# A change to a kernel

A Trainium2 kernel in raw Bass. Each change is traced through the code before it is run; then its result is given, and at the end why.

## The inputs

From the reference program:

~~~python
D_MODEL = 1024
BATCH = 1
SEQ = 2048
DEPTH = 2
DEC_BATCH = 1
DEC_SEQ = 32
PAST_LEN = 2048
CHUNK = 64
Q_BLOCK = 128
HEAD_DIM = 64
D_MIX = D_MODEL
A_WIDTH = D_MIX // 2
A_HEADS = A_WIDTH // HEAD_DIM
A_KV_HEADS = A_HEADS // 4
A_GROUP = A_HEADS // A_KV_HEADS
IDX_HEADS = A_HEADS
IDX_DIM = HEAD_DIM
IDX_W_SCALE = (IDX_HEADS * IDX_DIM) ** -0.5
TOPK_MAX = 256
B_WIDTH = D_MIX // 4
B_HEADS = B_WIDTH // HEAD_DIM
C_WIDTH = D_MIX // 4
C_HEADS = C_WIDTH // HEAD_DIM
ROPE_THETA = 10000.0
EPS = 1e-6
_SIZES = (A_WIDTH, A_KV_HEADS * HEAD_DIM, A_KV_HEADS * HEAD_DIM, A_WIDTH,
          IDX_HEADS * IDX_DIM, IDX_DIM, IDX_HEADS,
          B_WIDTH, B_WIDTH, B_WIDTH, B_WIDTH,
          C_WIDTH, C_WIDTH, C_WIDTH, C_WIDTH)
SPLIT_IDX = tuple(int(s) for s in np.cumsum(_SIZES)[:-1])
N_IN = int(sum(_SIZES))
kernel_name = 'hymba_dsa_hgrn2_retention_stream_step'
_drawn_inputs = setup_inputs
def setup_inputs(seed: int = 0) -> dict:
    key = jax.random.key(seed)
    ks = jax.random.split(key, 16)
    nrm = jax.random.normal
    f32 = jnp.float32
    return {
        'x_prompt': nrm(ks[0], (BATCH, SEQ, D_MODEL), f32),
        'x_sample': nrm(ks[1], (DEC_BATCH, DEC_SEQ, D_MODEL), f32),
        'cache_k': nrm(ks[2], (DEPTH, DEC_BATCH, PAST_LEN, A_KV_HEADS, HEAD_DIM), f32),
        'cache_v': nrm(ks[3], (DEPTH, DEC_BATCH, PAST_LEN, A_KV_HEADS, HEAD_DIM), f32),
        'cache_idx_k': nrm(ks[4], (DEPTH, DEC_BATCH, PAST_LEN, IDX_DIM), f32),
        'state_hgrn': 0.5 * nrm(ks[5], (DEPTH, DEC_BATCH, B_HEADS, HEAD_DIM, HEAD_DIM), f32),
        'state_ret': 4.0 * nrm(ks[6], (DEPTH, DEC_BATCH, C_HEADS, HEAD_DIM, HEAD_DIM), f32),
        'norm_g': 1.0 + 0.02 * nrm(ks[7], (DEPTH, D_MODEL), f32),
        'w_in': nrm(ks[8], (DEPTH, D_MODEL, N_IN), f32) * (D_MODEL ** -0.5),
        'q_norm_g': 1.0 + 0.02 * nrm(ks[9], (DEPTH, HEAD_DIM), f32),
        'k_norm_g': 1.0 + 0.02 * nrm(ks[10], (DEPTH, HEAD_DIM), f32),
        'hgrn_lb_logits': 0.5 * nrm(ks[11], (DEPTH, B_WIDTH), f32),
        'hgrn_norm_g': 1.0 + 0.02 * nrm(ks[12], (DEPTH, HEAD_DIM), f32),
        'ret_norm_g': 1.0 + 0.02 * nrm(ks[13], (DEPTH, HEAD_DIM), f32),
        'w_out': nrm(ks[14], (DEPTH, D_MIX, D_MODEL), f32) * (D_MIX ** -0.5),
    }
def setup_inputs(seed=0):
    import zlib
    import numpy as np
    out = dict(_drawn_inputs(seed))
    spreads = {}
    factors = {'q_norm_g': 27.395, 'hgrn_norm_g': 7.044, 'ret_norm_g': 6.365}
    for name, (base, spread) in spreads.items():
        noise = np.random.default_rng([zlib.crc32(name.encode()), seed]).standard_normal(out[name].shape)
        drawn = base * np.exp(spread * noise) if base else spread * noise
        out[name] = __import__('jax').numpy.asarray(drawn.astype(out[name].dtype))
    for name, factor in factors.items():
        out[name] = (out[name] * factor).astype(out[name].dtype)
    return out
~~~

## The kernel

This version passes the check below. Parts that the changes do not touch are left out, as marked.

~~~python
from contextlib import ExitStack
import numpy as np
import concourse.bass as bass
from concourse import mybir
F32 = mybir.dt.float32
BF16 = mybir.dt.bfloat16
F16 = mybir.dt.float16
I32 = mybir.dt.int32
ALU = mybir.AluOpType
ACT = mybir.ActivationFunctionType
AX_X = mybir.AxisListType.X
P = 128
HD = 64
HALF = HD // 2
CHUNK = 64
A_HEADS, KV_HEADS = 8, 2
GRP = A_HEADS // KV_HEADS
EPS = 1e-6
IDX_W_SCALE = (A_HEADS * HD) ** -0.5
WIN = 32
NIT = 24
ACT_COUNTS = 0.45
BIG = 1e30
W_SCALE = 1024.0
# ... lines 25 to 31 stand in the diff
GOFF = {n: sum(w for _, w in GROUPS[:i]) for i, (n, _) in enumerate(GROUPS)}
N_IN = sum(w for _, w in GROUPS)
NG = len(GROUPS)
PJ_BANKS = 4
AX_BANKS = 3
CHAINS = 2
PIECE = 512
ACT_G = {"bqf": 1, "big": 2, "cvg": 3, "aq": 4, "ag": 5}
DVE_G = {"big": 1, "cqk": 2, "cvg": 3, "iq": 4, "kvi": 5, "aq": 6, "ag": 7}
DVE_STEPS = 49
class Steps:
    def __init__(self, eng, sem, base=0):
        self.eng, self.sem, self.base, self.n = eng, sem, base, 0
    def __call__(self, ins):
        self.n += 1
        ins.then_inc(self.sem, 1)
        self.eng.wait_ge(self.sem, self.base + self.n)
def build(nc, xin, cache_k, cache_v, cache_i, st_h, st_r, norm_g, w_in, q_g, k_g, lb_logits, h_g, r_g, w_out,
          c_rope, c_ident, c_causal, c_dmat, c_lrow, c_ksc, c_gt, c_bmask, c_pow,
          xs, k_p, v_p, ik_p, hg_p, rt_p, k_s, v_s, ik_s, hg_s, rt_s):
    DEPTH, D = w_in.shape[0], w_out.shape[3]
    DC = D // P
    SEQ = k_p.shape[1]
    TS = k_s.shape[1]
    PAST = cache_k.shape[2]
    NB = SEQ // P
    NPB = PAST // P
    K_P, K_S = min(256, SEQ // 4), min(256, (PAST + TS) // 4)
    NBLK = NB + 1
    def scratch(name, shape, dt=F32):
        return nc.dram_tensor(name, shape, dt, kind="Internal").ap()
    k16_d = scratch("k16_d", [2, P, SEQ + TS], F16)
    ik16_d = scratch("ik16_d", [2, P, SEQ + TS], F16)
    q16_d, iq16_d = scratch("q16_d", [NBLK, P, 8 * P], F16), scratch("iq16_d", [NBLK, P, 8 * P], F16)
    iw_d, y_d = scratch("iw_d", [NBLK, P, 8]), scratch("y_d", [NBLK, P, D])
    def rows(b):
        return (b * P, P) if b < NB else (SEQ, TS)
    def rows_in(l, r0, T):
        return xs[l, r0:r0 + T, :] if l else xin[r0:r0 + T, :]
    def recurrent_half(l, sem):
        with ExitStack() as ctx:
            def sb(name, shape, dt=F32):
                return ctx.enter_context(nc.sbuf_tensor(f"{name}_{l}", shape, dt))
            wh, wl = sb("w_in_hi", [P, DC * N_IN], F16), sb("w_in_lo", [P, DC * N_IN], F16)
# ... lines 76 to 83 left out
            ng = sb("ng", [P, DC])
# ... lines 85 to 88 left out
            hTh, hTl = sb("hTh", [P, 2, DC, P], F16), sb("hTl", [P, 2, DC, P], F16)
# ... lines 90 to 127 left out
            trh = [t[:].bitcast(F16).rearrange("p (c t) -> p c t", c=DC) for t in TR]
            attv = ATT[:].rearrange("p (c t) -> p c t", c=4)
            consts, states_in, x_in = sem("consts"), sem("states_in"), sem("x_in")
            w_stage_in = [sem(f"w_stage_in{i}") for i in range((W_STAGES + len(SPARE) * DC) // 2)]
            w_hi_ok, w_lo_ok = sem("w_hi_ok"), [sem(f"w_lo_ok{g}") for g in range(NG)]
            chunks = [(g, c) for g in range(NG) for c in range(DC)]
            prep, gains, w_scaled = sem("prep"), sem("gains"), sem("w_scaled")
            x_sq, x_ms, x_rs, xh_ok, xl_ok, xT_ok, hTh_ok, hTl_ok = (sem(n) for n in (
                "x_sq", "x_ms", "x_rs", "xh_ok", "xl_ok", "xT_ok", "hTh_ok", "hTl_ok"))
            proj, act_read, dve_read = sem("proj"), sem("act_read"), sem("dve_read")
            bqfT_ok, bq_copied, ef_ok, f_ok, lf_ok, b_ok, eb_ok, kt_ok, hq_ok = (sem(n) for n in (
                "bqfT_ok", "bq_copied", "ef_ok", "f_ok", "lf_ok", "b_ok", "eb_ok", "kt_ok", "hq_ok"))
            k2t_ok, k2_ok, atth_ok, atth_m = (sem(n) for n in ("k2t_ok", "k2_ok", "atth_ok", "atth_m"))
            rpc_ok, cqkT_ok, cqkT_c, cqs_ok, attr_ok, attr_m = (sem(n) for n in (
                "rpc_ok", "cqkT_ok", "cqkT_c", "cqs_ok", "attr_ok", "attr_m"))
            oh_ok, or_ok, sqo_ok, msoh, rsoh, sh_ok, yb_ok = (sem(n) for n in (
                "oh_ok", "or_ok", "sqo_ok", "msoh", "rsoh", "sh_ok", "yb_ok"))
            rpi_ok, iqT_ok, iqh_ok, iql_ok = sem("rpi_ok"), sem("iqT_ok"), sem("iqh_ok"), sem("iql_ok")
            sqk_ok, msk, rsk_ok, ki_ok, kh_ok, kl_ok, kiT_ok, kiT_c, av_ok = (sem(n) for n in (
                "sqk_ok", "msk", "rsk_ok", "ki_ok", "kh_ok", "kl_ok", "kiT_ok", "kiT_c", "av_ok"))
            sqa_ok, msa, rsa_ok, aq_ok, aqT_ok, qh_ok, ql_ok = (sem(n) for n in (
                "sqa_ok", "msa", "rsa_ok", "aq_ok", "aqT_ok", "qh_ok", "ql_ok"))
            dve_step, even_heads = sem("dve_step"), sem("even_heads")
            st_q, st_iq, st_ki, st_k, st_v, st_y, st_st = (sem(n) for n in (
                "st_q", "st_iq", "st_ki", "st_k", "st_v", "st_y", "st_st"))
            own = list(range(W_STAGES))
            six, seven = (list(range(W_STAGES + DC * i, W_STAGES + DC * i + DC)) for i in range(2))
            stage_of = six + seven + own + six[:4] + six[4:] + seven[:4] + seven[4:] + own + seven[:4] + seven[4:] + own + seven[:4] + own + own
            def weights(g, c, half):
                n0, wd = DC * GOFF[GROUPS[g][0]] + c * GROUPS[g][1], GROUPS[g][1]
                return half[:, n0:n0 + wd]
            def stage(i):
                u, wd = stage_of[i], GROUPS[chunks[i][0]][1]
                if u < W_STAGES:
                    return wst[:, u, 0:wd]
                g, k = SPARE[(u - W_STAGES) // DC], (u - W_STAGES) % DC
                n0 = (DC * GOFF[GROUPS[g][0]]) // 2 + 512 * (k % (DC // 2))
                half = wh if k < DC // 2 else wl
                return half[:].bitcast(F32)[:, n0:n0 + wd]
            def arrived(i):
                return w_stage_in[stage_of[i] // 2], 16 * sum(stage_of[j] // 2 == stage_of[i] // 2 for j in range((i | 1) + 1))
            def last_in(u, i):
                return max((j for j in range(i) if stage_of[j] == u), default=None)
            def staged_over(g):
# ... lines 172 to 178 stand in the diff
            def wait(eng, s, value):
                if isinstance(value, int) and value <= 0:
                    return
                eng.wait_ge(s, value)
            block = ctx.enter_context(nc.Block())
            @block.sync
            def _(sp):
                def load_x(b):
                    r0, T = rows(b)
                    sp.dma_start(x[0:T, :], rows_in(l, r0, T)).then_inc(x_in, 16)
                def store_pairs(dst, b, T, hi, lo, done):
                    for half, src in enumerate((hi, lo)):
                        for kv in range(2):
                            sp.dma_start(dst[b, half * HD:(half + 1) * HD, kv * 4 * T:(kv + 1) * 4 * T],
                                         src[kv * HD:(kv + 1) * HD, :, 0:T]).then_inc(done, 16)
                load_x(0)
                sp.dma_start(ng[:], norm_g[l, :, :]).then_inc(gains, 16)
                for i, (g, c) in enumerate(chunks):
                    if i == DC:
                        for d, s in ((rope[:], c_rope[:, :, :]), (causal[:], c_causal[:, :]), (dmat[:], c_dmat[:, :, :]),
                                     (lrow[:], c_lrow[:, :, :]), (ksc[:], c_ksc[:, :, :]), (gt[:], c_gt[:, :, :]),
                                     (bmask[:], c_bmask[:, :]), (qg[:], q_g[l, :, :]), (kg[:], k_g[l, :, :]),
                                     (hg[:], h_g[l, :, :]), (rg[:], r_g[l, :, :])):
                            sp.dma_start(d, s).then_inc(consts, 16)
                    before = last_in(stage_of[i], i)
                    if before is not None:
                        sp.wait_ge(*low_done(before))
                    sp.dma_start(stage(i), weights(g, c, w_in[l])).then_inc(arrived(i)[0], 16)
                for b in range(NBLK):
                    if b >= 1:
                        sp.wait_ge(ql_ok, b)
                        store_pairs(q16_d, b - 1, P, qh, ql, st_q)
                    r0, T = rows(b)
                    dst_k, dst_v, dst_i = (k_p, v_p, ik_p) if b < NB else (k_s, v_s, ik_s)
                    o0 = r0 if b < NB else 0
                    if b == NB:
                        sp.wait_ge(sh_ok, 2 * NB)
                        for j in range(4):
                            sp.dma_start(hg_p[l, j, :, :], head_square(S2, j)).then_inc(st_st, 16)
                            sp.dma_start(rt_p[l, j, :, :], head_square(R2, j)).then_inc(st_st, 16)
                        sp.wait_ge(st_st, 8 * 16)
# ... lines 220 to 257 left out
            def _(pe):
                mm = nc.tensor.matmul
                def transposes(dst, src, T):
                    for c, s in enumerate(src):
                        last = nc.tensor.transpose(dst[:, c, 0:T], s, ident[0:T, 0:T])
                    return last
                def x_transposes(t):
                    for bank, src in enumerate((xh, xl)):
                        pe.wait_ge(xh_ok if bank == 0 else xl_ok, t + 1)
                        wait(pe, kiT_c if bank == 0 else iql_ok, t)
                        for k in range(DC):
                            last = nc.tensor.transpose(trh[bank][:, k, :], src[:, k * P:(k + 1) * P], identh[:])
                        last.then_inc(xT_ok, 1)
                def project(t, T, par, n, c0=0, c1=DC):
# ... lines 272 to 282 left out
                    if isinstance(t, int) and t == 0:
                        pe.wait_ge(w_lo_ok[g], DC)
                    out = PJ[g % PJ_BANKS][0:T, 0:wd]
                    for c in range(c0, c1):
                        mm(out, hTh[:, par, c, 0:T], weights(g, c, wh), start=(c == 0), stop=False)
                        mm(out, hTh[:, par, c, 0:T], weights(g, c, wl), start=False, stop=False)
                        last = mm(out, hTl[:, par, c, 0:T], weights(g, c, wh), start=False, stop=(c == DC - 1))
                    if c1 == DC:
                        last.then_inc(proj, 1)
                def block_of(t, T, par):
# ... lines 293 to 342 left out
                    transposes(trv[1], [qrp[0:T, c * P:(c + 1) * P] for c in range(4)], T).then_inc(iqT_ok, 1)
                    pe.wait_ge(attr_m, t + 1)
                    pe.wait_ge(sh_ok, 2 * t + 1)
                    pe.wait_ge(yb_ok, 2 * t + 1)
                    recurrence(T, cqs, R2, attr, cv, cks, or_ok)
                    project(t, T, par, "ag", 0, 3)
                    pe.wait_ge(kl_ok, t + 1)
                    for c, s in enumerate((akh[:, 0:P], akh[:, P:2 * P], akl[:, 0:P], akl[:, P:2 * P])):
                        last = nc.tensor.transpose(trh[0][:, c, 0:T], s[0:T, :], identh[0:T, 0:T])
                    last.then_inc(kiT_ok, 1)
                    project(t, T, par, "ag", 3, 5)
                    if T == P:
                        x_transposes(t + 1)
                    project(t, T, par, "ag", 5, DC)
                def query_transposes(t, T):
                    pe.wait_ge(aq_ok, t + 1)
                    transposes(attv, [qrp[0:T, c * P:(c + 1) * P] for c in range(4)], T).then_inc(aqT_ok, 1)
                def recurrence(T, q, state, att, v, kend, done):
                    for p in range(2):
                        mm(OU[0:T, p * P:(p + 1) * P], q[:, p, 0:T], state[:, p, :], start=(p == 0), stop=False)
                    for h in range(4):
                        mm(OU[0:T, h * HD:(h + 1) * HD], att[0:T, h, 0:T], v[0:T, h * HD:(h + 1) * HD],
                           start=False, stop=(h == 3))
                    for p in range(2):
                        ke = kend[0:T, p, :] if len(kend.shape) == 3 else kend[0:T, p * P:(p + 1) * P]
                        last = mm(OU[:, 256 + p * P:256 + (p + 1) * P], ke, v[0:T, p * P:(p + 1) * P], start=True, stop=True)
                    last.then_inc(done, 1)
                pe.wait_ge(prep, 1)
                x_transposes(0)
                block_of(0, P, 0)
                if NB > 2:
                    with pe.Fori(1, NB - 1, 2) as t:
                        block_of(t, P, 1)
                        block_of(t + 1, P, 0)
                block_of(NB - 1, P, 1)
                block_of(NB, TS, 0)
                query_transposes(NB, TS)
            @block.scalar
            def _(act):
                A = nc.scalar.activation
                def split_weights(g0, g1):
# ... lines 384 to 391 stand in the diff
                    A(xh[:].bitcast(BF16), x[:], ACT.Square, accum_out=ssx[:]).then_inc(x_sq, 1)
                def x_high(t):
                    act.wait_ge(x_rs, t + 1)
                    A(xh[:], x[:], ACT.Copy, scale=rsx[:, 0:1]).then_inc(xh_ok, 1)
                def hT_high(t, par):
                    act.wait_ge(xT_ok, 2 * t + 1)
                    A(hTh[:, par], trh[0], ACT.Copy).then_inc(hTh_ok, 1)
                def read_proj(t, n):
                    act.wait_ge(proj, t * NG + GI[n] + 1)
                def block_of(t, T, par):
                    pj = {n: PJ[GI[n] % PJ_BANKS] for n in GI}
                    read_proj(t, "bqf")
                    wait(act, bqfT_ok, t)
                    A(bqf[0:T, :, :], pj["bqf"][0:T, :].rearrange("p (c n) -> p c n", c=4), ACT.Copy, scale=UNSCALE).then_inc(act_read, 1)
                    if isinstance(t, int) and t == 0:
                        split_weights(2, 3)
                    if not isinstance(t, int) or t > 0:
                        query_high(t - 1, P)
                    read_proj(t, "big")
                    wait(act, oh_ok, t)
                    A(bi[0:T, :], pj["big"][0:T, 0:256], ACT.Copy, scale=UNSCALE)
                    wait(act, yb_ok, 2 * t)
                    A(gb[0:T, :], pj["big"][0:T, 256:512], ACT.Tanh, scale=UNSCALE / 2).then_inc(act_read, 1)
                    act.wait_ge(bqfT_ok, t + 1)
                    A(ef[:, :, 0:T], trv[0][:, 2:4, 0:T], ACT.Exp, scale=-1.0).then_inc(ef_ok, 1)
                    A(bqT[:, :, 0:T], trv[0][:, 0:2, 0:T], ACT.Copy).then_inc(bq_copied, 1)
                    if isinstance(t, int) and t == 0:
                        split_weights(3, 4)
                    act.wait_ge(f_ok, t + 1)
                    A(fT[:, :, 0:T], fT[:, :, 0:T], ACT.Ln).then_inc(lf_ok, 1)
                    act.wait_ge(b_ok, t + 1)
                    wait(act, kt_ok, t)
                    wait(act, atth_ok, t)
                    A(qe[:, :, 0:T], bT[:, :, 0:T], ACT.Exp).then_inc(eb_ok, 1)
                    if T > WIN:
                        A(qw[:, :, WIN:T], qw[:, :, WIN:T], ACT.Exp).then_inc(eb_ok, 1)
                    else:
                        A(qw[:, :, 0:T], bT[:, :, 0:T], ACT.Exp).then_inc(eb_ok, 1)
                    for p in range(2):
                        A(k2T[:, p, 0:T], bT[:, p, 0:T], ACT.Exp, scale=-1.0, bias=bT[:, p, T - 1:T])
                        for i in range(T // WIN):
# ... lines 433 to 435 left out
                    if isinstance(t, int) and t == 0:
                        split_weights(4, 6)
# ... lines 438 to 447 left out
                    if isinstance(t, int) and t == 0:
                        split_weights(6, 8)
# ... lines 450 to 468 left out
                    A(iqh[:, :, 0:T], trv[1][:, :, 0:T], ACT.Copy).then_inc(iqh_ok, 1)
                    act.wait_ge(ki_ok, t + 1)
                    A(akh[0:T, :], aki[0:T, :], ACT.Copy).then_inc(kh_ok, 1)
                    act.wait_ge(or_ok, t + 1)
                    act.wait_ge(msoh, 2 * t + 1)
                    A(sqo[0:T, :], OU[0:T, 0:256], ACT.Square).then_inc(sqo_ok, 1)
                    act.wait_ge(kiT_ok, t + 1)
                    wait(act, st_ki, 64 * t)
                    A(kiT[:, :, 0:T], trh[0][:, 0:4, 0:T], ACT.Copy).then_inc(kiT_c, 1)
                    if T == P:
                        hT_high(t + 1, 1 - par)
                    read_proj(t, "ag")
                    wait(act, st_y, 48 * t)
                    A(ga[0:T, :], pj["ag"][0:T, :], ACT.Tanh, scale=UNSCALE / 2).then_inc(act_read, 1)
                def query_high(t, T):
                    act.wait_ge(aqT_ok, t + 1)
                    wait(act, st_q, 64 * t)
                    A(qh[:, :, 0:T], attv[:, :, 0:T], ACT.Copy).then_inc(qh_ok, 1)
                act.wait_ge(prep, 1)
                x_squares(0)
                x_high(0)
                split_weights(0, 1)
                hT_high(0, 0)
                split_weights(1, 2)
                block_of(0, P, 0)
                if NB > 2:
                    with act.Fori(1, NB - 1, 2) as t:
                        block_of(t, P, 1)
                        block_of(t + 1, P, 0)
                block_of(NB - 1, P, 1)
                block_of(NB, TS, 0)
                query_high(NB, TS)
            @block.gpsimd
            def _(pool):
                def rsqrt(src_ok, done, out, in_, value):
                    pool.wait_ge(src_ok, value)
                    nc.gpsimd.tensor_tensor(out, in_, mhalf[0:in_.shape[0], 0:in_.shape[1]], ALU.pow).then_inc(done, 1)
                def block_of(t, T):
                    if T == P:
                        rsqrt(x_ms, x_rs, rsx[:], ssx[:], t + 2)
                    rsqrt(msoh, rsoh, rso[0:T, 0, :], sso[0:T, 0, :], 2 * t + 1)
# ... lines 510 to 527 stand in the diff
                        block_of(t, P)
                block_of(NB, TS)
            @block.vector
            def _(dve):
                V = nc.vector
                def bc(ap, shape, axis):
                    return ap.unsqueeze(axis).broadcast_to(shape)
                def mean_square(step, ss, sq, n, done, width=HD):
                    step(V.tensor_reduce(ss, sq.rearrange("p (h d) -> p h d", h=n), AX_X, ALU.add))
                    V.tensor_scalar(ss, ss, 1.0 / width, EPS, ALU.mult, ALU.add).then_inc(done, 1)
                def rotate(step, t, T, src, dst, nh, read=(), done=()):
                    cos, sin = rope[0:T, t, 0:HALF], rope[0:T, t, HALF:HD]
                    s3 = src.rearrange("p (g d) -> p g d", d=HALF)
                    s4 = src.rearrange("p (h g d) -> p h g d", g=2, d=HALF)
                    d4 = dst.rearrange("p (h g d) -> p h g d", g=2, d=HALF)
                    a, b = rt1[0:T, 0:nh * HD], rt2[0:T, 0:nh * HD]
                    a3 = a.rearrange("p (g d) -> p g d", d=HALF)
                    a4 = a.rearrange("p (h g d) -> p h g d", g=2, d=HALF)
                    b4 = b.rearrange("p (h g d) -> p h g d", g=2, d=HALF)
                    step(V.tensor_tensor(a3, s3, bc(cos, [T, 2 * nh, HALF], 1), ALU.mult))
                    step(V.tensor_tensor(b4[:, :, 0, :], s4[:, :, 1, :], bc(sin, [T, nh, HALF], 1), ALU.mult))
                    step(V.tensor_tensor(b4[:, :, 1, :], s4[:, :, 0, :], bc(sin, [T, nh, HALF], 1), ALU.mult), *read)
                    step(V.tensor_tensor(d4[:, :, 0, :], a4[:, :, 0, :], b4[:, :, 0, :], ALU.subtract))
                    step(V.tensor_tensor(d4[:, :, 1, :], a4[:, :, 1, :], b4[:, :, 1, :], ALU.add), *done)
                def state_update(step, state, decay, done, value):
                    u = OU[:, 256:512].rearrange("p (c n) -> p c n", c=2)
                    ut3 = ut.rearrange("p (c n) -> p c n", c=2)
                    step(V.tensor_tensor(ut3, u, bc(bmask[:], [P, 2, P], 1), ALU.mult))
                    for p in range(2):
                        step(V.scalar_tensor_tensor(out=state[:, p, :], in0=state[:, p, :], scalar=decay[:, p:p + 1],
                                                    in1=ut3[:, p, :], op0=ALU.mult, op1=ALU.add),
                             *((done, value) if p == 1 else ()))
                def block_of(t, T, par):
                    base = t * DVE_STEPS if isinstance(t, int) else dve.snap(t * DVE_STEPS)
                    n = [0]
                    def step(ins, done=None, value=None):
                        if done is not None:
                            ins.then_inc(done, 1)
                            dve.wait_ge(done, value)
                            return
                        n[0] += 1
                        ins.then_inc(dve_step, 1)
                        dve.wait_ge(dve_step, base + n[0])
                    def was_read(group):
                        return dve_read, t * len(DVE_G) + DVE_G[group]
                    kind = 0 if T == P else 1
                    nw = T // WIN
                    pj = {g: PJ[GI[g] % PJ_BANKS] for g in GI}
                    def read_proj(g):
                        dve.wait_ge(proj, t * NG + GI[g] + 1)
                    def gate(out, x, group):
                        step(V.scalar_tensor_tensor(out=out, in0=out, scalar=1.0, in1=x, op0=ALU.add, op1=ALU.mult),
                             *was_read(group))
                    first = isinstance(t, int) and t == 0
                    if not isinstance(t, int) or t > 0:
                        query_low(t - 1, P)
                    dve.wait_ge(ef_ok, t + 1)
                    fv = fT[:, :, 0:T]
                    step(V.tensor_scalar(ef[:, :, 0:T], ef[:, :, 0:T], 1.0, None, ALU.add))
                    step(V.reciprocal(ef[:, :, 0:T], ef[:, :, 0:T]))
                    for p in range(2):
                        step(V.tensor_scalar(fT[:, p, 0:T], ef[:, p, 0:T], lbl[:, 1, p:p + 1], lbl[:, 0, p:p + 1],
# ... lines 590 to 595 stand in the diff
                    gb3, gc3 = (g[0:T, :].rearrange("p (h d) -> p h d", h=4) for g in (gb, gc))
                    step(V.tensor_tensor(gb3, gb3, bc(hg[0:T, :], h3, 1), ALU.mult))
                    dve.wait_ge(lf_ok, t + 1)
                    for p in range(2):
                        step(V.tensor_tensor_scan(bT[:, p, 0:T], ones[:, 0:T], fT[:, p, 0:T], 0.0, ALU.mult, ALU.add),
                             *((b_ok, t + 1) if nw == 1 and p == 1 else ()))
                    for p in range(2):
                        if nw > 1:
                            if p == 0:
                                wait(dve, atth_ok, t)
                            step(V.tensor_tensor(qw[:, p, WIN:T].rearrange("p (w s) -> p w s", s=WIN),
                                                 bT[:, p, WIN:T].rearrange("p (w s) -> p w s", s=WIN),
                                                 bT[:, p, WIN - 1:T - 1:WIN].unsqueeze(2).broadcast_to([P, nw - 1, WIN]),
                                                 ALU.subtract), *((b_ok, t + 1) if p == 1 else ()))
                    dve.wait_ge(eb_ok, 2 * t + 2)
                    step(V.tensor_tensor(qe[:, :, 0:T], qe[:, :, 0:T], bqT[:, :, 0:T], ALU.mult))
                    if nw > 1:
                        step(V.tensor_tensor(qw[:, :, WIN:T], qw[:, :, WIN:T], bqT[:, :, WIN:T], ALU.mult))
                    dve.wait_ge(kt_ok, t + 1)
                    for p in range(2):
# ... lines 616 to 621 stand in the diff
                    rotate(step, t, T, pj["cqk"][0:T, :], rpc[0:T, :], 8, was_read("cqk"))
                    step(V.tensor_tensor(cks[0:T, :].rearrange("p (h d) -> p h d", h=4),
                                         rpc[0:T, 256:512].rearrange("p (h d) -> p h d", h=4),
                                         ksc[0:T, kind, :].unsqueeze(2).broadcast_to(h3), ALU.mult), rpc_ok, t + 1)
                    dve.wait_ge(act_read, t * len(ACT_G) + ACT_G["cvg"])
                    gate(gc[0:T, :], pj["cvg"][0:T, 256:512], "cvg")
                    step(V.tensor_tensor(gc3, gc3, bc(rg[0:T, :], h3, 1), ALU.mult))
                    dve.wait_ge(cqkT_c, t + 1)
                    step(V.tensor_tensor(cqs[:, :, 0:T], trv[1][:, 0:2, 0:T], lrow[:, :, 0:T], ALU.mult), cqs_ok, t + 1)
                    dve.wait_ge(atth_ok, t + 1)
                    attp = ATT[:].rearrange("p (h t) -> p h t", h=4)
                    for i in range(nw):
                        m = (i + 1) * WIN
                        tw = slice(i * WIN, m)
                        step(V.tensor_tensor(atth[0:m, :, tw], attp[0:m, :, tw], bc(causal[0:m, tw], [m, 4, WIN], 1), ALU.mult),
                             *((atth_m, t + 1) if i == nw - 1 else ()))
                    if first:
                        split_weights(6, 8)
                    if T == P:
                        x_mean_square(t + 1)
                    read_proj("iq")
                    wait(dve, aqT_ok, t)
                    rotate(step, t, T, pj["iq"][0:T, :], qrp[0:T, :], 8, was_read("iq"), (rpi_ok, t + 1))
                    def mixer_out(j, state, decay, y, gate):
                        dve.wait_ge(sqo_ok, 2 * t + 1 + j)
                        mean_square(step, sso[0:T, j, :], sqo[0:T, :], 4, msoh)
                        state_update(step, state, decay, sh_ok, 2 * t + 1 + j)
                        dve.wait_ge(rsoh, 2 * t + 1 + j)
                        wait(dve, st_y, 48 * t)
                        y3 = y[0:T, :].rearrange("p (h d) -> p h d", h=4)
                        o3 = OU[0:T, 0:256].rearrange("p (h d) -> p h d", h=4)
                        step(V.tensor_tensor(y3, o3, rso[0:T, j, :].unsqueeze(2).broadcast_to(h3), ALU.mult))
                        step(V.tensor_tensor(y[0:T, :], y[0:T, :], gate[0:T, :], ALU.mult), yb_ok, 2 * t + 1 + j)
                    mixer_out(0, S2, elast, yb, gb)
                    dve.wait_ge(attr_ok, t + 1)
                    step(V.tensor_tensor(attr[0:T, :, 0:T], attp[0:T, :, 0:T], dmat[0:T, :, 0:T], ALU.mult), attr_m, t + 1)
                    kvi = pj["kvi"]
                    read_proj("kvi")
                    dve.wait_ge(sqk_ok, t + 1)
                    mean_square(step, ssk[0:T, :], sqk[0:T, :], 2, msk)
                    wait(dve, kiT_ok, t)
# ... lines 663 to 667 left out
                    step(V.tensor_tensor(k3, kvi[0:T, 0:P].rearrange("p (h d) -> p h d", h=2),
                                         rsk[0:T, :].unsqueeze(2).broadcast_to([T, 2, HD]), ALU.mult), *was_read("kvi"))
                    step(V.tensor_tensor(k3, k3, bc(kg[0:T, :], [T, 2, HD], 1), ALU.mult))
                    rotate(step, t, T, sqk[0:T, :], ak[0:T, :], 2, (), (ki_ok, t + 1))
                    dve.wait_ge(kh_ok, t + 1)
                    V.tensor_tensor(akl[0:T, :], aki[0:T, :], akh[0:T, :], ALU.subtract).then_inc(kl_ok, 1)
                    if T == P:
                        x_low(t + 1)
                    dve.wait_ge(act_read, t * len(ACT_G) + ACT_G["aq"])
                    mean_square(step, ssa[0:T, :], sqa[0:T, :], 8, msa)
                    dve.wait_ge(iqh_ok, t + 1)
                    V.tensor_tensor(iql[:, :, 0:T], trv[1][:, :, 0:T], iqh[:, :, 0:T], ALU.subtract).then_inc(iql_ok, 1)
                    dve.wait_ge(rsa_ok, t + 1)
                    a3 = sqa[0:T, :].rearrange("p (h d) -> p h d", h=8)
                    step(V.tensor_tensor(a3, pj["aq"][0:T, :].rearrange("p (h d) -> p h d", h=8),
                                         rsa[0:T, :].unsqueeze(2).broadcast_to([T, 8, HD]), ALU.mult), *was_read("aq"))
                    step(V.tensor_tensor(a3, a3, bc(qg[0:T, :], [T, 8, HD], 1), ALU.mult))
                    if T == P:
                        hT_low(t + 1, 1 - par)
                    dve.wait_ge(iqT_ok, t + 1)
                    rotate(step, t, T, sqa[0:T, :], qrp[0:T, :], 8, (), (aq_ok, t + 1))
                    dve.wait_ge(or_ok, t + 1)
                    mixer_out(1, R2, gt[:, kind, :], yc, gc)
                    read_proj("ag")
                    dve.wait_ge(act_read, t * len(ACT_G) + ACT_G["ag"])
                    gate(ga[0:T, :], pj["ag"][0:T, :], "ag")
                    if T == P:
                        assert n[0] == DVE_STEPS, n[0]
                def query_low(t, T):
                    dve.wait_ge(qh_ok, t + 1)
                    V.tensor_tensor(ql[:, :, 0:T], attv[:, :, 0:T], qh[:, :, 0:T], ALU.subtract).then_inc(ql_ok, 1)
                def x_mean_square(t):
                    dve.wait_ge(x_sq, t + 1)
                    V.tensor_scalar(ssx[:], ssx[:], 1.0 / D, EPS, ALU.mult, ALU.add).then_inc(x_ms, 1)
                def x_low(t):
                    dve.wait_ge(xh_ok, t + 1)
                    V.scalar_tensor_tensor(out=xl[:], in0=x[:], scalar=rsx[:, 0:1], in1=xh[:], op0=ALU.mult,
                                           op1=ALU.subtract).then_inc(xl_ok, 1)
                def hT_low(t, par):
                    dve.wait_ge(xT_ok, 2 * t + 2)
                    V.tensor_copy(hTl[:, par], trh[1]).then_inc(hTl_ok, 1)
# ... lines 709 to 714 stand in the diff
                V.memset(mhalf[:], -0.5)
                V.tensor_copy(identh[:], ident[:])
                dve.wait_ge(gains, 16)
                V.tensor_scalar(ng[:], ng[:], W_SCALE, None, ALU.mult).then_inc(prep, 1)
                dve.wait_ge(prep, 1)
                x_mean_square(0)
                V.memset(ones[:], 1.0)
                V.memset(S2[:], 0.0)
                V.memset(R2[:], 0.0)
                x_low(0)
                split_weights(0, 1)
                hT_low(0, 0)
                V.memset(kt[:], 0.0)
                V.memset(atth[:], 0.0)
                V.tensor_copy(lbl[:, 0, :], lbt[:, l, :])
                V.tensor_copy(lbl[:, 1, :], oml[:, l, :])
                dve.wait_ge(consts, 16 * 11)
                V.tensor_scalar(rope[:], rope[:], UNSCALE, None, ALU.mult)
                V.tensor_scalar(hg[:], hg[:], UNSCALE / 2, None, ALU.mult)
                V.tensor_scalar(rg[:], rg[:], UNSCALE / 2, None, ALU.mult).then_inc(prep, 1)
                dve.wait_ge(prep, 2)
                split_weights(1, 3)
                block_of(0, P, 0)
                if NB > 2:
                    with dve.Fori(1, NB - 1, 2) as t:
                        block_of(t, P, 1)
                        block_of(t + 1, P, 0)
                block_of(NB - 1, P, 1)
                block_of(NB, TS, 0)
                query_low(NB, TS)
    def attention_half(l, sem):
        with ExitStack() as ctx:
            def sb(name, shape, dt=F32):
                return ctx.enter_context(nc.sbuf_tensor(f"{name}_{l}", shape, dt))
            wo = [sb("w_out_hi", [P, DC, D], F16), sb("w_out_lo", [P, DC, D], F16)]
            LS = PAST + TS
            keys = [[[sb(f"key{n}{h}_{c}", [P, L], F16) for h in ("h", "l")] for n in range(3)]
                    for c, L in (("p", SEQ), ("s", LS))]
            va = [sb("va_p", [P, NB, 2, HD + 1]), sb("va_s", [P, NPB + 1, 2, HD + 1])]
            stg = [sb("stg0", [P, PIECE]), sb("stg1", [P, PIECE])]
            identb = sb("identb", [P, 4, P], BF16)
# ... lines 756 to 769 left out
            yTh, yTl = sb("yTh", [P, DC, P], F16), sb("yTl", [P, DC, P], F16)
# ... lines 771 to 810 left out
            def max_tiles(j):
                return [(h, i, c0, wd) for i, (c0, wd) in enumerate(tiles(keys_of(j)[1])) for h in range(8)]
# ... lines 813 to 822 left out
            items = [("w", n, h) for n in range(DC) for h in range(D // PIECE)]
# ... lines 824 to 838 left out
            def plan():
# ... lines 840 to 844 left out
                for u, (n, part) in enumerate(((2, 0), (0, 0), (1, 0), (2, 1), (0, 1), (1, 1))):
# ... lines 846 to 859 left out
                for j in range(NBLK):
# ... lines 861 to 869 left out
                    if searched(j):
# ... lines 871 to 873 left out
                        first = [("mask", searches[u - 3], 3)] if u >= 3 else []
                        for k, (h, c0, wd, _) in enumerate(idx_tiles(j)):
# ... lines 876 to 881 left out
                            job("DVE", "accumulate", j, k, 1.04 * wd + (240 if h else 70), wish + 0.03, ("relu", j, k), *first)
# ... lines 883 to 892 left out
                    for i, cost in enumerate(parts):
# ... lines 894 to 896 left out
                    for k, (h, i, c0, wd) in enumerate(max_tiles(j)):
# ... lines 898 to 911 left out
                    for i, (k0, kw, kv) in enumerate(steps(j)):
# ... lines 913 to 938 left out
                while True:
                    best = None
                    for e in heads:
                        pick = None
                        for kind, jobs in heads[e].items():
                            if at[e, kind] == len(jobs):
                                continue
# ... lines 946 to 966 left out
            ax_of = {use: u for u, use in enumerate(ax_uses)}
# ... lines 968 to 1050 left out
            def _(pe):
                mm = nc.tensor.matmul
                key_pairs_seen = []
                def key_pair(c, n, end):
                    for part in range(1 + (end > KEY_PARTS[0][1])):
                        if (c, n, part) in key_pairs_seen:
                            continue
# ... lines 1058 to 1155 left out
                def project(j, half):
# ... lines 1157 to 1164 left out
                    for c in range(DC):
                        mm(X[0:T, :], yTh[:, c, 0:T], wo[0][:, c, cols], start=(c == 0), stop=False)
                        mm(X[0:T, :], yTh[:, c, 0:T], wo[1][:, c, cols], start=False, stop=False)
                        last = mm(X[0:T, :], yTl[:, c, 0:T], wo[0][:, c, cols], start=False, stop=(c == DC - 1))
# ... lines 1169 to 1227 left out
            def _(pool):
# ... lines 1229 to 1236 left out
                def pair(n, _):
# ... lines 1238 to 1243 left out
                    G.tensor_tensor(lo, src[0:r], hi[0:r], ALU.subtract).then_inc(s["pair_ok"], 1)
# ... lines 1245 to 1251 left out
                def bisect(j, i):
# ... lines 1253 to 1261 left out
                    G.tensor_scalar(v["mid"], v["mid"], v["dlt"], stp[0:T, u % 3, i + 1:i + 2],
                                    ALU.add, ALU.subtract).then_inc(s[f"mid_ok{p}"], 1)
# ... lines 1264 to 1267 left out
            def _(dve):
                V = nc.vector
                step = Steps(dve, s["b_step"])
                def low_half(i, _):
                    dve.wait_ge(s["hi_ok"], i + 1)
                    src, hi, lo, scale = pair_of(i)
                    V.scalar_tensor_tensor(out=lo, in0=src, scalar=scale, in1=hi, op0=ALU.mult,
                                           op1=ALU.subtract).then_inc(s["lo_ok"], 1)
# ... lines 1276 to 1312 left out
                def y_low(j, half):
                    T = queries(j)
                    dve.wait_ge(s["yTh_ok"], 2 * j + half + 1)
                    V.tensor_tensor(yTl[:, 4 * half:4 * half + 4, 0:T], X[:].rearrange("p (c t) -> p c t", c=4)[:, :, 0:T],
                                    yTh[:, 4 * half:4 * half + 4, 0:T], ALU.subtract).then_inc(s["yTl_ok"], 1)
# ... lines 1318 to 1352 left out
                def mask(j, part):
# ... lines 1354 to 1366 left out
                    if part == 0:
                        dve.wait_ge(s[f"mid_ok{chain(j)}"], NIT * (turn(j) + 1))
                        step(V.tensor_tensor(v["lo"], v["mid"], last, ALU.subtract))
# ... lines 1370 to 1374 left out
                    elif part == 2:
                        step(V.tensor_tensor_scan(x, out, gt_hi, 0.0, ALU.add, ALU.subtract))
# ... lines 1377 to 1388 left out
    with ExitStack() as whole:
# ... lines 1390 to 1395 left out
        with ExitStack() as ctx:
# ... lines 1397 to 1409 left out
            def _(dve):
# ... lines 1411 to 1415 left out
                for l in range(DEPTH):
                    step(nc.vector.tensor_tensor(lg[:, l, :], lg[:, l, :], mx[:], ALU.subtract))
# ... lines 1418 to 1441 left out
def shape_constants(seq, past, ts):
# ... lines 1443 to 1457 left out
    for p in range(2):
        for j in range(2):
            r = slice(64 * j, 64 * j + 64)
            lrow[r, p, :] = np.exp((n + 1.0) * lg[2 * p + j])
            for v, T in enumerate((P, ts)):
                gt[r, v, p] = np.exp(T * lg[2 * p + j])
    for v, T in enumerate((P, ts)):
# ... lines 1465 to 1483 left out
def kernel(x_prompt, x_sample, cache_k, cache_v, cache_idx_k, state_hgrn, state_ret, norm_g, w_in, q_norm_g,
# ... lines 1485 to 1489 left out
    xp, xsm, ck, cv, ci, sh, sr, ng, wi, qg, kg, lb, hg, rg, wo = arr
    depth, d = ng.shape
# ... lines 1492 to 1496 left out
    ins = [np.concatenate([xp[0], xsm[0]], 0), ck.reshape(depth, past, 2 * HD).transpose(0, 2, 1),
           cv.reshape(depth, past // P, P, 2 * HD).transpose(0, 2, 1, 3), ci[:, 0].transpose(0, 2, 1), sh[:, 0], sr[:, 0],
           ng.reshape(depth, d // P, P).transpose(0, 2, 1),
# ... lines 1500 to 1507 left out
    for i, a in enumerate(ins):
# ... lines 1509 to 1511 left out
    for i, shape in enumerate(outs):
# ... lines 1513 to 1520 left out
~~~

## The check

Each version is built for the chip and then run in the instruction-level simulator with its race detector on. The run must end, and the outputs must be finite and agree with the reference within bounds. A version can fail by a data race, a semaphore race, a deadlock, NaN or inf, wrong values, a read of memory that it has not written, or a refusal by the build. The simulator fills memory that was never written with NaN and refuses most reads of bytes that still belong to an earlier tile.

## Change 1, to the kernel above

~~~diff
--- before.py
+++ after.py
@@ -25,7 +25,7 @@
 UNSCALE = 1.0 / W_SCALE
 W_STAGES = 4
 SPARE = (6, 7)
-POOL_LOW = (3, 4, 5)
+POOL_FROM, POOL_LOW = 2, (2, 5, 7)
 MASKED = 30000.0
 GROUPS = [("bqf", 512), ("big", 512), ("cqk", 512), ("cvg", 512), ("iq", 512), ("kvi", 328), ("aq", 512), ("ag", 512)]
 GI = {n: i for i, (n, _) in enumerate(GROUPS)}
@@ -172,7 +172,9 @@
                 units = range(W_STAGES + DC * SPARE.index(g), W_STAGES + DC * SPARE.index(g) + DC) if g in SPARE else ()
                 return [j for j in (last_in(u, DC * g) for u in units) if j is not None]
             def low_done(i):
-                return w_lo_ok[chunks[i][0]], chunks[i][1] + 1
+                return w_lo_ok[chunks[i][0]], DC
+            def on_pool(i):
+                return chunks[i][0] >= POOL_FROM and chunks[i][1] in POOL_LOW
             def head_square(state, j):
                 r = slice(HD * (j % 2), HD * (j % 2) + HD)
                 return state[r, j // 2, r]
@@ -384,8 +386,8 @@
                     for i in range(DC * g0, DC * g1):
                         g, c = chunks[i]
                         act.wait_ge(*arrived(i))
-                        for j in staged_over(g) if c == 0 else ():
-                            act.wait_ge(*low_done(j))
+                        for g2 in sorted({chunks[j][0] for j in staged_over(g)}) if c == 0 else ():
+                            act.wait_ge(w_lo_ok[g2], DC)
                         A(weights(g, c, wh), stage(i), ACT.Copy, scale=ng[:, c:c + 1]).then_inc(w_hi_ok, 1)
                 def x_squares(t):
                     act.wait_ge(x_in, 16 * t + 16)
@@ -510,18 +512,16 @@
                     rsqrt(msk, rsk_ok, rsk[0:T, :], ssk[0:T, :], t + 1)
                     rsqrt(msa, rsa_ok, rsa[0:T, :], ssa[0:T, :], t + 1)
                     rsqrt(msoh, rsoh, rso[0:T, 1, :], sso[0:T, 1, :], 2 * t + 2)
-                def split_low(g, n_scaled):
-                    for i in range(DC * g, DC * g + DC):
-                        c = chunks[i][1]
-                        pool.wait_ge(w_hi_ok, i + 1)
-                        nc.gpsimd.tensor_scalar(stage(i), stage(i), ng[:, c:c + 1], None, ALU.mult).then_inc(w_scaled, 1)
-                        n_scaled += 1
-                        pool.wait_ge(w_scaled, n_scaled)
-                        nc.gpsimd.tensor_tensor(weights(g, c, wl), stage(i), weights(g, c, wh), ALU.subtract).then_inc(w_lo_ok[g], 1)
+                def split_low(i, n):
+                    g, c = chunks[i]
+                    pool.wait_ge(w_hi_ok, i + 1)
+                    nc.gpsimd.tensor_scalar(stage(i), stage(i), ng[:, c:c + 1], None, ALU.mult).then_inc(w_scaled, 1)
+                    pool.wait_ge(w_scaled, n)
+                    nc.gpsimd.tensor_tensor(weights(g, c, wl), stage(i), weights(g, c, wh), ALU.subtract).then_inc(w_lo_ok[g], 1)
                 pool.wait_ge(prep, 1)
                 rsqrt(x_ms, x_rs, rsx[:], ssx[:], 1)
-                for k, g in enumerate(POOL_LOW):
-                    split_low(g, DC * k)
+                for n, i in enumerate(i for i in range(len(chunks)) if on_pool(i)):
+                    split_low(i, n + 1)
                 block_of(0, P)
                 if NB > 1:
                     with pool.Fori(1, NB) as t:
@@ -590,6 +590,8 @@
                                              ALU.mult, ALU.add))
                     dve.wait_ge(bq_copied, t + 1)
                     step(V.tensor_scalar(kkT[:, :, 0:T], fv, -1.0, 1.0, ALU.mult, ALU.add), f_ok, t + 1)
+                    if first:
+                        split_weights(3, 4)
                     dve.wait_ge(act_read, t * len(ACT_G) + ACT_G["big"])
                     gate(gb[0:T, :], pj["big"][0:T, 256:512], "big")
                     h3 = [T, 4, HD]
@@ -616,6 +618,8 @@
                         step(V.tensor_tensor(kt[:, p, 0:nw, 0:T], kt[:, p, 0:nw, 0:T],
                                              bc(kkT[:, p, 0:T], [P, nw, T], 1), ALU.mult))
                     step(V.tensor_tensor(k2T[:, :, 0:T], k2T[:, :, 0:T], kkT[:, :, 0:T], ALU.mult), hq_ok, t + 1)
+                    if first:
+                        split_weights(4, 6)
                     read_proj("cqk")
                     wait(dve, cqkT_ok, t)
                     wait(dve, or_ok, t)
@@ -709,6 +713,8 @@
                 def split_weights(g0, g1):
                     for i in range(DC * g0, DC * g1):
                         g, c = chunks[i]
+                        if on_pool(i):
+                            continue
                         dve.wait_ge(w_hi_ok, i + 1)
                         V.scalar_tensor_tensor(out=weights(g, c, wl), in0=stage(i), scalar=ng[:, c:c + 1],
                                                in1=weights(g, c, wh), op0=ALU.mult, op1=ALU.subtract).then_inc(w_lo_ok[g], 1)
~~~

### Trace

1. Hunks in the order of the diff.
   - `POOL_LOW = (3, 4, 5)` (groups) becomes `POOL_FROM, POOL_LOW = 2, (2, 5, 7)` (first group, and chunk numbers inside each group).
   - `low_done(i)` now returns `w_lo_ok[g], DC` in place of `w_lo_ok[g], c + 1`. `on_pool(i)` is new.
   - ACT `split_weights`: the waits over `staged_over(g)` become one wait at DC per staged group.
   - GpSimd `split_low` works on one chunk and walks all pool chunks of groups 2 to 7. It touches `w_hi_ok`, `w_scaled`, `w_lo_ok[g]`, `stage(i)` and `wl`.
   - DVE `block_of`: `split_weights(3, 4)` after `f_ok`, `split_weights(4, 6)` after `hq_ok`, for t = 0.
   - DVE `split_weights` skips pool chunks.

2. Which chunks each engine takes. DC = 1024/128 = 8 and NG = 8, giving 64 chunks. GpSimd takes c = 2, 5, 7 of groups 2 to 7: 18, 21, 23, 26, 29, 31, ..., 58, 61, 63, which is 18 chunks. DVE takes groups 0 and 1 whole and c = 0, 1, 3, 4, 6 of each later group. Its calls cover (0,1), (1,3), (3,4), (4,6), (6,8), so every group from 0 to 7. Each `w_lo_ok[g]` therefore receives exactly 8 increments. Nothing is split twice or left out.

3. Can two engines incrementing one `w_lo_ok[g]` make a wait ambiguous? With groups 2 and up fed by both DVE and GpSimd, a threshold of c + 1 could be met by either engine's chunks. The printed waits now all use DC: PE `pe.wait_ge(w_lo_ok[g], DC)`, ACT `act.wait_ge(w_lo_ok[g2], DC)`, SP `low_done`. The value 8 needs all increments, so no semaphore race shows here. `w_scaled` is raised only by GpSimd, and `n + 1` runs 1 to 18 in step with its increments.

4. Are the new operands legal and ordered? GpSimd reads and writes SBUF only (`stage(i)`, `ng`, `wh`, `wl`), and the Trainium skill's PSUM page bars it only from PSUM. The in-place scaling of `stage(i)` comes after `w_hi_ok >= i + 1`, so ACT's read of it is finished. The subtract waits on `w_scaled`, which covers the GpSimd read after write. DVE reads other chunks' stages. No conflict.

5. The SP load loop needs the slot table. With `own` = 0..3, `six` = 4..11, `seven` = 12..19, `stage_of` runs:
   - chunks 0-7: 4..11 (group 0); 8-15: 12..19 (group 1)
   - 16-19: 0..3; 20-23: 4..7 (group 2)
   - 24-27: 8..11; 28-31: 12..15 (group 3)
   - 32-35: 16..19; 36-39: 0..3 (group 4)
   - 40-43: 12..15; 44-47: 16..19 (group 5)
   - 48-51: 0..3; 52-55: 12..15 (group 6)
   - 56-59: 0..3; 60-63: 0..3 (group 7)

   The pieces add up to 8 + 8 + 12·4 = 64, as needed.

6. Does a wait for a whole group ever name a group not yet fully loaded? The code is `before = last_in(stage_of[i], i)` and then `sp.wait_ge(*low_done(before))`.
   - First trips: i = 0..19 have no predecessor. i = 20 gives before = 0, `w_lo_ok[0] >= 8`; chunks 0-7 are all issued.
   - i = 28: before = 8, group 1, all issued.
   - Middle: i = 36: before = 16, group 2, whose last chunk 23 is issued. i = 40: before = 28, group 3, issued through 31. i = 44: before = 32, group 4, issued through 39.
   - i = 48: before = 36, group 4. i = 52: before = 40, group 5, issued through 47.
   - i = 56: before = 48, group 6, issued through 55.
   - i = 60: slot 0, before = 56, and `chunks[56]` = (7, 0). The wait is `w_lo_ok[7] >= 8`. Chunks 60 to 63 are themselves in group 7 and their loads stand behind this wait on SP.

7. Can `w_lo_ok[7]` reach 8 some other way? Its increments come only from the DVE line and the GpSimd line, each after `w_hi_ok >= i + 1`. For chunk 60 that is 61. The 61st `w_hi_ok` increment is ACT's on chunk 60, after `act.wait_ge(*arrived(60))`. `arrived(60)` is `w_stage_in[0]` at 16 times the number of loads into units 0 and 1 through index 61: 16, 17, 36, 37, 48, 49, 56, 57, 60, 61, so 160. Without loads 60 and 61 it stops at 128. Hence ACT stops at chunk 60, `w_hi_ok` stays at 60, and `w_lo_ok[7]` stays at 4 at most (56, 57, 59 from DVE, 58 from GpSimd). SP needs 8. The cycle SP → `w_lo_ok[7]` → `w_hi_ok` → `arrived(60)` → SP is closed. Under the old `c + 1` the same wait was for 1, which chunk 56 alone satisfied.

8. Does something fail before that? ACT's `split_weights(3, 4)` stands before its `f_ok` wait. DVE's call for group 3 follows `bq_copied`, which ACT raises earlier, so the two do not block each other. DVE's (4, 6) follows `kt_ok` and `eb_ok`; the load of 44 waits for group 4, which DVE and GpSimd can both finish since 36-39 are issued. ACT's overwrite of the spare areas: for g = 6 units 4..11 last held 20-27, groups 2 and 3; for g = 7 units 12..19 last held 52-55 and 44-47, groups 6 and 5. Waiting for whole groups covers those reads. No earlier race appears. Some ACT lines near `split_weights(4, 6)` and (6, 8) are left out, but they cannot supply the missing loads.

9. GpSimd also stands in the path: all its split chunks come before `block_of(0, P)`, so at chunk 61 it waits for `w_hi_ok >= 62` and never serves `msoh`. This is a consequence of the same stop.

10. Weighing. The new shared semaphore and the GpSimd writes check out. The self-wait of group 7 at i = 60 holds on every schedule, since slots 0..3 are used twice inside one group. The forecast is a hang in the first layer's recurrent half, with SP at `w_lo_ok[7] >= 8`.

Verdict before the run: it deadlocks (chance of passing: 2 in 100).

### Result

The version deadlocked.

~~~text
DeadlockException: Deadlock detected!
simulate(): machine quiescent with 42 timeline(s) still parked — deadlock:
  core 0 I-1001: parked on SemWait { wait: SyncWait { sync_type: semaphore, id: 165, ant_name: Some("rpi_ok"), wait_mode: sem_ge_imm, wait_value: Some(1), wait_reg: None }, receive_overhead_ns: 29 }
  core 0 I-217: parked on SemWait { wait: SyncWait { sync_type: semaphore, id: 124, ant_name: Some("w_lo_ok7"), wait_mode: sem_ge_imm, wait_value: Some(8), wait_reg: None }, receive_overhead_ns: 0 }
  core 0 I-2512: parked on SemWait { wait: SyncWait { sync_type: semaphore, id: 106, ant_name: Some("w_stage_in0"), wait_mode: sem_ge_imm, wait_value: Some(160), wait_reg: None }, receive_overhead_ns: 8 }
[cut]
~~~

## Trying a fix

Steps 6 and 7 found this: `w_lo_ok7` >= 8 is SP's wait before chunk 60, and `w_stage_in0` >= 160 is ACT's on `arrived(60)`. `rpi_ok` follows from it; the message is cut. SP needs only chunks 56 to 59 finished: count 4, `W_STAGES`.

~~~diff
--- before.py
+++ after.py
@@ -205,5 +205,5 @@
                     before = last_in(stage_of[i], i)
                     if before is not None:
-                        sp.wait_ge(*low_done(before))
+                        sp.wait_ge(low_done(before)[0], W_STAGES if chunks[before][0] == g else DC)
                     sp.dma_start(stage(i), weights(g, c, w_in[l])).then_inc(arrived(i)[0], 16)
                 for b in range(NBLK):
~~~

Before load 60 only chunks 56 to 59 can raise `w_lo_ok[7]`, so 4 means all four slots are free, whichever engine finished last. Later increments follow load 60 and therefore the four counted ones, so loads 61 to 63 may repeat the wait for 4. Other reuses keep `DC`. The remaining risk is a left-out ACT or SP line that needs GpSimd's block before its splits end; ACT already reached chunk 60, which makes that unlikely. Chance of passing: 90 in 100.

The patched version passed the check.

The pass confirms the cycle and the count of 4; the patched version was not run on a chip. The patch cures the fault and keeps all of the GpSimd sharing. It does not bring back an overlap that the kernel before the change had: load 60 waits for chunks 56 to 59, not for 56 alone. The forecast's remaining risk rested on left-out lines.

## Why change 1 failed

The rule comes from the code: a wait must not need increments that depend on work behind it on its own queue. Before the change `c + 1` kept it, and one splitting engine per group raised the count in chunk order, so a count named a chunk. The Trainium skill's page on debugging hangs lists unsatisfiable waits as a cause, so a chip would likely hang too (not run).

The trace in hindsight. The forecast was right, by the right cause. Steps 6 and 7 decided it, and their figures hold when recounted. Step 8 named `kt_ok`, whose increment is in left-out lines; ACT reached chunk 60 only after its wait for `w_lo_ok[6]` at 8, which needs DVE's split of group 6 behind DVE's `kt_ok` wait, so DVE had passed that wait. The patched version keeps the engine sharing of steps 3 and 4 for groups 2 to 7, and its pass settles those points for the simulator.

To carry over. When a slot-reuse wait is widened from one chunk's count to its whole group's, check that no increment it now counts depends on work behind the wait on its own queue. A slot used twice inside one group breaks this: the wait then needs chunks whose loads stand behind it.
